# A change to a kernel

A Trainium2 kernel in raw Bass. Each change is traced through the code before it is run; then its result is given, and at the end why.

## The inputs

From the reference program:

~~~python
D_MODEL = 1024
BATCH = 1
SEQ = 256
DEPTH = 2
HEAD_DIM = 64
CHUNK = 64
FOX_HEADS = 4
FOX_BLOCK = 128
GLA_HEADS = 4
GLA_LOWRANK = 16
GLA_TAU = 16.0
RET_HEADS = 4
ROPE_THETA = 10000.0
SSD_HEADS = 8
SSD_GROUPS = 2
SSD_STATE = 64
SSD_CONV = 4
SSD_INNER = SSD_HEADS * HEAD_DIM
SSD_CONV_CH = SSD_INNER + 2 * SSD_GROUPS * SSD_STATE
FOX_W = FOX_HEADS * HEAD_DIM
GLA_W = GLA_HEADS * HEAD_DIM
RET_W = RET_HEADS * HEAD_DIM
N_BRANCH = 4
FFN_HIDDEN = ((8 * D_MODEL + 3 * 256 - 1) // (3 * 256)) * 256
NORM_EPS = 1e-6
IN_SPLITS = (FOX_W, FOX_W, FOX_W, FOX_HEADS,
             GLA_W, GLA_W, GLA_W, GLA_LOWRANK, GLA_W,
             RET_W, RET_W, RET_W, RET_W,
             SSD_INNER, SSD_CONV_CH, SSD_HEADS,
             N_BRANCH * D_MODEL)
N_IN = sum(IN_SPLITS)
N_BRANCHES = 4
BRANCH_WIDTH = D_MODEL // N_BRANCHES
MOBA_HEADS = 4
MOBA_HEAD_DIM = BRANCH_WIDTH // MOBA_HEADS
MOBA_BLOCK = 256
MOBA_TOPK = 3
Q_BLOCK = 128
CONV_WIDTH = 3
DIFF_HEADS = 4
def setup_inputs(seed=0):
    out = dict(first_inputs(seed))
    for name, value in second_inputs(seed + 1).items():
        if name != "x":
            out[name + "_2"] = value
    return out
def setup_inputs(seed=0):
    import zlib
    import numpy as np
    out = dict(_drawn_inputs(seed))
    spreads = {}
    factors = {'fox_qn': 3.825,
     'fox_kn': 5.695,
     'gla_norm': 2.858,
     'ret_norm': 2.851,
     'ssd_conv_b': 3.059,
     'diff_lambda_2': 2.89,
     'ssd_norm': 2.985,
     'diff_subln_g_2': 3.668,
     'pool_scale_2': 2.999,
     'ffn_norm_g_2': 2.861}
    for name, (base, spread) in spreads.items():
        noise = np.random.default_rng([zlib.crc32(name.encode()), seed]).standard_normal(out[name].shape)
        drawn = base * np.exp(spread * noise) if base else spread * noise
        out[name] = jnp.asarray(drawn.astype(out[name].dtype))
    for name, factor in factors.items():
        out[name] = (out[name] * factor).astype(out[name].dtype)
    return out
~~~

## The kernel

This version passes the check below. Parts that the changes do not touch are left out, as marked.

~~~python
import math
from contextlib import ExitStack
import numpy as np
import concourse.bass as bass
from concourse import mybir
F32 = mybir.dt.float32
# ... lines 7 to 12 stand in the diff
P = 128
D = 1024
S = 256
KT = D // P
NT = S // P
# ... lines 18 to 25 left out
FB = 256
RAW = 6
# ... lines 28 to 37 left out
def constants():
    a = np.arange(P)
    j, t = a[:, None], a[None, :]
    parts = [
# ... lines 42 to 45 left out
        ("clamp", np.concatenate([(j <= t) * BIG, np.full((P, P), BIG), (j <= t) * BIG], 1)),
# ... lines 47 to 55 left out
    at = 0
# ... lines 57 to 61 left out
    return np.eye(P, dtype=np.float32)
# ... lines 63 to 99 left out
    at, out = 0, []
# ... lines 101 to 123 left out
def block_chunks(wa, wb, wd):
    J = wa.shape[1] // FB
# ... lines 126 to 177 left out
def program(nc, a, out, stop=99):
    ctx = ExitStack()
    with ctx:
# ... lines 181 to 186 left out
        def sb(name, shape, dtype=F32, at=None):
            size = int(np.prod(shape[1:])) * 4
            if at is None:
                at = top[0]
                top[0] += size + (-size) % 32
                assert top[0] <= base + room, (name, top[0] - base, room)
            return nc.alloc_sbuf_tensor_at(name, shape, dtype, offset=at)
        ring_at = top[0]
        raw = sb("raw", [P, RAW, 2048])
        lo = sb("w_lo", [P, RAW, 2048], F32R, at=ring_at)
# ... lines 197 to 200 left out
        u_at = top[0]
# ... lines 202 to 204 left out
        ghi = sb("ghi", [P, 2, NT, P], F32R, at=u_at)
        glo = sb("glo", [P, 2, NT, P], F32R, at=u_at + 2048)
        ghi2 = sb("ghi2", [P, 2, NT, P], F32R, at=u_at + 16384)
# ... lines 208 to 213 stand in the diff
        y = sb("y", [P, D], at=u_at + 11264)
        y_hi = sb("y_hi", [P, D], F32R, at=u_at + 11264)
        y_lo = sb("y_lo", [P, D], F32R, at=u_at + 28672)
# ... lines 217 to 335 left out
        bank = [ctx.enter_context(nc.psum_tensor(f"bank{i}", [P, 512], F32)) for i in range(8)]
# ... lines 337 to 341 left out
        def sem(name):
            return ctx.enter_context(nc.semaphore(name))
        full = [sem(f"bank_full{i}") for i in range(8)]
        free = [sem(f"bank_free{i}") for i in range(8)]
        raw_full = [sem(f"raw_full{i}") for i in range(RAW)]
        hi_ready = sem("hi_ready")
        lo_ready = sem("lo_ready")
        w_used = sem("w_used")
        half_done = sem("half_done")
        up_done = sem("branch_half_done")
        x_loaded, cst_loaded, par_loaded = sem("x_loaded"), sem("cst_loaded"), sem("par_loaded")
        narrow_rounded, narrow_split, glab_loaded = sem("narrow_rounded"), sem("narrow_split"), sem("glab_loaded")
        ident_loaded, bias_loaded = sem("ident_loaded"), sem("bias_loaded")
        par2_loaded, rows_out, bias_in, fgain_in, stored = (sem(n) for n in
            ("par2_loaded", "bias_rows_out", "bias_in", "final_gain_in", "stored"))
        narrow_loaded, tiles_set = sem("narrow_loaded"), sem("constant_tiles_set")
        tri_ready = sem("triangles_ready")
        strips_zeroed = sem("strips_zeroed")
        angles_ready, rot_ready, rates_ready = sem("angles_ready"), sem("rotary_ready"), sem("rates_ready")
        lam_summed, lam_exp = sem("lambda_sums"), sem("lambda_exp")
        first_in = [sem(f"first_weights_in{i}") for i in range(3)]
# ... lines 363 to 368 stand in the diff
        rows_gained = sem("rows_gained")
        pick_ready = sem("pick_ready")
        gather_hi = sem("gather_hi")
        normal_out, slots_zeroed, places_ready, slots_filled = (sem(n) for n in
            ("normal_rows_out", "slots_zeroed", "places_ready", "slots_filled"))
        pulsed = sem("pool_pulsed")
        rows_normal, root_ready = sem("rows_normal"), sem("final_root_ready")
        y_rounded, squared, base_ready, gained, inverse_ready, scaled = (sem(n) for n in
            ("last_rows_rounded", "final_squares", "final_base_ready", "final_columns_gained", "final_inverse_ready", "final_columns_scaled"))
        slot_in, xg_in, y_out, rows_back, x_summed = (sem(n) for n in
            ("slot_in", "gathered_rows_in", "expert_rows_out", "expert_rows_back", "x_summed"))
        moe_gain_in = sem("moe_gain_in")
        dve_link, act_link, pool_link = sem("vector_link"), sem("scalar_link"), sem("pool_link")
# ... lines 382 to 385 left out
                     moba_exp=4, moba_p=4, conv_in=1, dif_exp=8, dif_p=4, kq2_hi=4, y_split=1, d_ss=1, d_rstd=1, y_dif=1, y_conv=1,
                     y_hi_b=4, merged_b=8, whole_b=4, m_hi_b=4)
        T = {name: sem(name) for name in STEPS}
# ... lines 389 to 395 stand in the diff
        def up_banks(k, n, br):
            if k[0] == "mix1":
                return ((0, 1), (2, 3), (X[0], X[1]), (X[2], X[3]))[br]
# ... lines 399 to 408 left out
        def claim(key, *banks, streamed=False):
            for b in banks:
                uses[b] += 1
                USE[key, b] = uses[b]
                if not streamed:
                    fulls[b] += 1
                    FULL[key, b] = fulls[b]
# ... lines 416 to 425 left out
        for k in phases:
            XREADY.append(last_x)
            if k[0] == "norm":
                for i in range(4):
                    claim(k, X[i])
                continue
            CH[k] = c
            if k[0] in ("mix1", "mix2"):
# ... lines 434 to 446 left out
                if k[0] == "mix1":
                    for i in range(1, ny):
                        claim((k, "yT", i), X[i % 4])
                    for n in range(2):
                        for br in range(4):
                            claim((k, "up", n, br), *up_banks(k, n, br), streamed=True)
# ... lines 453 to 455 left out
                for i in range(4):
                    claim((k, "mT", i), mbank(k, i))
                claim((k, "out"), 0, 1, 2, 3, streamed=True)
                HALF[k, "out"] = len(HALF) + 1
                c += 2 * nb + ny + 4
                last_x = [(b, USE[(k, "out"), b] + 1) for b in range(4)]
            else:
                J = FFJ[k[0]]
                FFB[k] = ffb
                if k[0] == "moe":
                    claim((k, "logits"), X[0])
                    claim((k, "router"), X[0])
                    claim((k, "rank"), X[1])
                    claim((k, "gather"), 2, 3)
                    u0, f0 = list(uses), list(fulls)
                    for j in range(J):
                        claim((k, "U", j), j % 2, streamed=True)
                        if j == J - 1:
                            claim((k, "next"), 2, 3)
                        claim((k, "T", j), j % 2)
                    claim((k, "D"), X[0], X[1], streamed=True)
                    JU, JF = [m - n for m, n in zip(uses, u0)], [m - n for m, n in zip(fulls, f0)]
                    HALF[k, "last"] = len(HALF) + 1
                    claim((k, "turned"), X[2])
                    for b in (2, 3):
                        uses[b], fulls[b] = uses[b] - 1, fulls[b] - 1
                    claim((k, "scatter"), X[3], 2, 3, X[2])
                    c += 2
                else:
# ... lines 485 to 491 stand in the diff
                    ffb += 2 * J
                    last_x = [(b, USE[(k, "D"), b] + 1) for b in X]
        END = c
        READY = dict(zip(phases, XREADY))
# ... lines 496 to 501 stand in the diff
            return USE[key, b] + 1
        def fl(key, b):
            return FULL[key, b]
# ... lines 505 to 510 left out
        def branch_sem(k, j):
            return (w_used, CH[k] + 32 + j // 4 + 1) if j % 4 == 3 else (up_done, UPS[k, j])
# ... lines 513 to 516 left out
        def walk(eng, J, u0, tr, u1, dn, middle=None, late=lambda: None):
            u0(0, 0, 0)
            u1(0, 0, 1)
            u0(1, 0, 2)
            tr(0, 0)
            u1(1, 0, 3)
            dn(0, 0, 4)
            n = (J - 3) // 2
            def blocks(first, end):
                with eng.Fori(first, end) as it:
                    for j in (1, 2):
                        u0(j + 1, it, 2 + 3 * j)
                        tr(j, it)
                        u1(j + 1, it, 3 + 3 * j)
                        dn(j, it, 4 + 3 * j)
            if middle is None:
                blocks(0, n)
            else:
                blocks(0, n // 2)
                middle()
                blocks(n // 2, n)
            for j in range(1 + 2 * n, J - 1):
                u0(j + 1, 0, 2 + 3 * j)
                tr(j, 0)
                u1(j + 1, 0, 3 + 3 * j)
                dn(j, 0, 4 + 3 * j)
            late()
            tr(J - 1, 0)
            dn(J - 1, 0, 3 * J - 1)
        def job_walk(eng, J, first, last, u0, tr, u1, dn, behind, late, after=lambda j: None):
# ... lines 547 to 584 left out
        def _(sp):
            def fetch_first():
                for i in range(4):
                    w = slice(512 * i, 512 * i + 512)
                    sp.dma_start(raw[:, 0, w], a["wdense"][0][:, w]).then_inc(first_in[i] if i < 3 else raw_full[0], 16)
                sp.dma_start(wsm[:, :, :, :].rearrange("p l k n -> p (l k n)"), a["narrow"]).then_inc(narrow_loaded, 16)
                sp.dma_start(gw2[0:16, :, :], a["gla_w2"].rearrange("l r n -> r l n")).then_inc(narrow_loaded, 16)
            def fetch(c, src, e=0, per=0):
# ... lines 593 to 598 stand in the diff
                if c == 2:
                    sp.dma_start(cst[:, :], a["cst"]).then_inc(cst_loaded, 16)
                if c == 0:
# ... lines 602 to 607 stand in the diff
            def job(e, expert, before):
                for o in range(per):
                    fetch(c0 - 1 + o, chunk(before, per - 1) if o == 1 else chunk(expert, max(o - 1, 0)), e, per)
            for n in range(per - 1):
                fetch(c0 + n, a["wexpert"][0, n])
            sp.wait_ge(routed, 1)
            nj = sp.value_load(jobs_i[0:1, MORE + 1:MORE + 2], min_val=NE, max_val=NE + MORE)
            with sp.Fori(1, NE) as e:
                job(e, e, e - 1)
            with sp.If(nj > NE):
                with sp.Fori(NE, nj) as e:
                    before, expert = (sp.value_load(jobs_i[0:1, bass.ds(e - NE + i, 1)], min_val=0, max_val=NE - 1) for i in range(2))
                    job(e, expert, before)
            before = sp.value_load(jobs_i[0:1, bass.ds(nj - NE, 1)], min_val=0, max_val=NE - 1)
            fetch(c0 - 1, chunk(before, per - 1), nj, per)
            for t in range(NT):
                for n in (1, 0):
                    if n == 1:
                        sp.wait_ge(norm_h, t + 1)
                    else:
                        sp.wait_ge(scaled, t + 1)
                    sp.dma_start(out[t * P:t * P + P, n * 512:n * 512 + 512], hrow[:, t, n * 512:n * 512 + 512]).then_inc(stored, 16)
            sp.wait_ge(stored, 16 * 2 * NT)
        @block.tensor
        def _(pe):
            mm = nc.tensor.matmul
            ident = ident_t[:, :]
            def tr(dst, src):
                return nc.tensor.transpose(dst, src, ident)
            def gemm_half(banks, c, k0, start, stop, it=0, middle=lambda: None):
                s, h = c % RAW, c % HI
# ... lines 639 to 688 left out
            def transposes_to(key, b, srcs):
                pe.wait_ge(free[b], use(key, b))
                for i, src in enumerate(srcs):
                    last = tr(bank[b][:, i * P:(i + 1) * P], src)
                last.then_inc(full[b], 1)
# ... lines 694 to 702 left out
            def next_norm(k):
                if k in NEXT and NEXT[k][2] != "moe":
                    norm(NEXT[k], (0, 1))
# ... lines 706 to 710 left out
            def values_across(key, b, pblk, v0, pairs=2):
# ... lines 712 to 715 left out
                last.then_inc(full[b], 1)
            def scores(hs, cols, lhs, rhs, start, done):
                for n, (a, b) in enumerate(((0, 0), (1, 0), (0, 1))):
                    for h in hs:
                        last = mm(bank[X[h]][:, cols], lhs(h, a), rhs(h, b), start=start and n == 0, stop=n == 2 and (start or done))
                        if n == 2 and done:
                            last.then_inc(full[X[h]], 1)
# ... lines 723 to 892 left out
            def attend2(k, pos):
# ... lines 894 to 958 left out
                elif pos in (16, 21):
                    b, key = X[2], (k, f"dy{0 if pos == 16 else 1}")
                    pe.wait_ge(free[b], use(key, b))
                    for t in range(NT):
                        last = tr(bank[b][:, t * S:t * S + P], oT2[:, t * P:t * P + P])
                    last.then_inc(full[b], 1)
            def mixer(k):
# ... lines 966 to 971 left out
                def branch_pair(br):
# ... lines 973 to 979 left out
                    for n in range(2):
                        banks = up_banks(k, n, br)
                        for b in banks:
                            pe.wait_ge(free[b], use((k, "up", n, br), b))
# ... lines 984 to 996 left out
                def branches():
                    c = c0 + 2 * nb
                    for j in range(4 * ny):
# ... lines 1000 to 1004 left out
                        if starts:
                            for b in banks:
                                pe.wait_ge(free[b], use((k, "up", n, br), b))
# ... lines 1008 to 1022 left out
                for pos in range(2 * nb):
                    n, half = divmod(pos, 2)
                    banks = [gbank(n, t, k) for t in range(NT)]
                    if half == 0:
                        for b in banks:
                            pe.wait_ge(free[b], use((k, "gemm", n), b))
                    gemm_half(banks, c0 + pos_step(k, pos), 4 * half, half == 0, half == 1,
                              middle=(lambda: rest_of_norm(k)) if pos == 0 else (lambda: merged_columns(0)) if not first and pos == 25 else lambda: None)
# ... lines 1031 to 1035 left out
                    if pos == 1 and k == phases[1]:
                        b = X[3]
                        pe.wait_ge(bias_loaded, 16 * 3)
                        pe.wait_ge(free[b], use("bias_rows", b))
                        mm(bank[b][0:8, 0:384], tab[0:33, :], onehot[0:33, :], start=True, stop=True).then_inc(full[b], 1)
# ... lines 1041 to 1056 left out
                for b in range(4) if first else range(2):
                    pe.wait_ge(free[b], use((k, "out"), b))
                def other_columns():
                    for b in (2, 3):
                        pe.wait_ge(free[b], use((k, "out"), b))
                for i in range(4):
                    pe.wait_ge(free[mbank(k, i)], ev((k, "mT", i), mbank(k, i)))
                    gemm_rows((0, 1, 2, 3), c, lambda kk, t: (mhi[:, 2 * i + kk, t * P:t * P + P], mlo[:, 2 * i + kk, t * P:t * P + P]),
                              i == 0, i == 3, by_half=i == 3, by_columns=i == 0 and not first,
                              middle=(lambda: next_norm(k)) if i == 3 else (lambda: merged_columns(1)) if i == 1
                              else other_columns if i == 0 and not first else lambda: None)
                    c += 1
            def feed_forward(k, J):
                c0 = CH[k]
                def up(j, it, c, half):
                    if j == 0:
                        for i in (2, 3) if half else (0,):
                            pe.wait_ge(free[X[i]], ev(("norm", k[1], k[0]), X[i]))
# ... lines 1075 to 1103 stand in the diff
            def gather(k):
                pe.wait_ge(rows_gained, NT)
                pe.wait_ge(pick_ready, 1)
                for i in range(2):
                    b = 2 + i
                    pe.wait_ge(free[b], use((k, "gather"), b))
# ... lines 1110 to 1113 left out
                    last.then_inc(full[b], 1)
            def scatter(k, J, nj):
                last = nj - 1
                def turned():
                    b = X[2]
                    pe.wait_ge(pick_ready, 2)
                    pe.wait_ge(free[b], use((k, "turned"), b))
                    for t in range(NT):
                        done = tr(bank[b][:, t * P:t * P + P], pick_g[:, t, :])
                    done.then_inc(full[b], 1)
                def spread(n):
# ... lines 1125 to 1127 left out
                    for b, t, half in SCATTER:
                        if half == n:
                            pe.wait_ge(free[b], use((k, "scatter"), b) + JU[b] * last)
                            mm(bank[b][:, :], pick_t[:, t, :], y_hi[:, n * 512:n * 512 + 512], start=True, stop=False)
                            mm(bank[b][:, :], pick_t[:, t, :], y_lo[:, n * 512:n * 512 + 512], start=False, stop=True).then_inc(full[b], 1)
# ... lines 1133 to 1155 left out
            def expert_job(k, J, e, first, last):
                c0, per = CH[k] - 1, 3 * J
                def up(j, it, c, half):
                    b = j % 2
                    if half == 0:
                        pe.wait_ge(free[b], use((k, "U", j), b) + 2 * it + JU[b] * e)
                    if j == 0:
                        pe.wait_ge(free[2 + half], ev((k, "gather"), 2 + half) + JU[2 + half] * e)
                    s, h = (c0 + c) % RAW, (c0 + c) % HI
                    pe.wait_ge(lo_ready, c0 + c + 1 + 6 * it + per * e)
                    for m in range(4):
                        kt, w = 4 * half + m, slice(m * 512, m * 512 + 512)
                        mm(bank[b][:, :], xhi[:, kt, 0:P], hi[:, h, w], start=kt == 0, stop=False)
                        mm(bank[b][:, :], xlo[:, kt, 0:P], hi[:, h, w], start=False, stop=False)
                        last = mm(bank[b][:, :], xhi[:, kt, 0:P], lo[:, s, w], start=False, stop=kt == KT - 1)
                    last.then_inc(w_used, 1)
                def next_rows():
                    pe.wait_ge(xg_in, 16 * e + 16)
                    for i in range(2):
                        b = 2 + i
                        pe.wait_ge(free[b], use((k, "next"), b) + JU[b] * e)
                        for m in range(4):
                            last = tr(bank[b][:, m * P:m * P + P], xg[:, (4 * i + m) * P:(4 * i + m + 1) * P])
                        last.then_inc(full[b], 1)
                def turn(j, it):
                    b = j % 2
                    if last and j == J - 1:
                        return
                    turn_block(j, it)
                def turn_block(j, it):
                    b = j % 2
                    pe.wait_ge(free[b], use((k, "T", j), b) + 2 * it + JU[b] * e)
                    tr(bank[b][:, 0:P], gprod[:, 0, 0:P])
                    tr(bank[b][:, P:2 * P], gprod[:, 0, P:2 * P]).then_inc(full[b], 1)
                def down(j, it, c):
                    if j == 0:
                        for b in (X[0], X[1]):
                            pe.wait_ge(free[b], use((k, "D"), b) + JU[b] * e)
# ... lines 1194 to 1198 left out
            for k, ready in zip(phases, XREADY):
# ... lines 1200 to 1206 left out
                else:
# ... lines 1208 to 1216 left out
                    last.then_inc(full[b], 1)
# ... lines 1218 to 1236 left out
        def _(act):
# ... lines 1238 to 1242 left out
            def go(dst, src, f, **kw):
                return nc.scalar.activation(dst, src, f, **kw)
# ... lines 1245 to 1350 left out
            def work1(k, pos):
# ... lines 1352 to 1422 left out
                elif pos == 20:
# ... lines 1424 to 1426 left out
                    go(kq[:, 0], E[:, 4:6, :], ACT.Copy).then_inc(T["kq_hi"], 1)
# ... lines 1428 to 1444 left out
            def work2(k, pos):
# ... lines 1446 to 1448 left out
                if pos in (2, 10):
                    key = (k, "aqk" if pos == 2 else "dqk")
                    for i, scale in ((0, 1.0), (2, 0.125 if pos == 2 else 32 ** -0.5)):
                        b = X[1 if i == 0 else 0]
                        wait_full(key, b)
                        go(kq2[:, i].rearrange("p a b -> p (a b)"), bank[b][:, :], ACT.Copy, scale=scale).then_inc(T["kq2_hi"], 1)
# ... lines 1455 to 1479 left out
            def round_y(k, i):
# ... lines 1481 to 1487 left out
                for j in range(2):
                    kt = 2 * i + j
                    src = ybT[:, j, :] if straight else bank[b][:, j * 256:j * 256 + 256]
# ... lines 1491 to 1532 left out
            def feed_forward(k, J):
                c0 = CH[k]
                def up_done(j, it, c):
                    conv(c0 + c + 2, it)
                    for t in range(NT):
                        act.wait_ge(w_used, c0 + c + 1 + 6 * it)
# ... lines 1539 to 1547 stand in the diff
                    b = 2 + i
                    act.wait_ge(full[b], fl((k, "gather"), b) + JF[b] * e)
                    go(xhi[:, 4 * i:4 * i + 4, 0:P], bank[b][:, :].rearrange("p (m n) -> p m n", m=4), ACT.Copy).then_inc(gather_hi, 1)
            def rows_done(k, J, o, e, by_half=False, halves=(0, 1)):
                for n in halves:
                    if by_half and n == 0:
                        act.wait_ge(half_done, HALF[k, "last"])
                    else:
                        act.wait_ge(w_used, CH[k] - 1 + o + 1 + 3 * J * e)
                    if by_half:
                        go(y_hi[:, n * 512:n * 512 + 512], bank[X[n]][:, :], ACT.Copy).then_inc(y_rounded, 1)
                    else:
                        go(y[:, n * 512:n * 512 + 512], bank[X[n]][:, :], ACT.Copy).then_inc(free[X[n]], 1)
            def expert_job(k, J, e, first, last):
                c0, per = CH[k] - 1, 3 * J
                def down(j, it, c):
                    if not (last and j == J - 2):
                        conv(c0 + c + 2, it, e, per)
                def up_done(j, it, c):
# ... lines 1567 to 1570 left out
                    go(silu[:, 0, :], bank[j % 2][:, 0:FB], ACT.Silu).then_inc(silu_done, 1)
                def turn(j, it):
                    b = j % 2
                    act.wait_ge(full[b], fl((k, "T", j), b) + it + JF[b] * e)
                    go(ghi[:, :, j % 2, :], bank[b][:, 0:FB].rearrange("p (a b) -> p a b", a=2), ACT.Copy).then_inc(ghi_done, 1)
                    if j == 0 and not first:
                        rows_done(k, J, 1, e, halves=(1,))
                job_walk(act, J, first, last, lambda j, it, c: conv(c0 + c + 2, it, e, per), turn, up_done, down, lambda: None, lambda: gathered(k, e + 1))
# ... lines 1579 to 1592 left out
            for k, ready in zip(phases, XREADY):
# ... lines 1594 to 1600 left out
                else:
                    def normalised(t):
                        act.wait_ge(rows_gained, t + 1)
                        go(hnorm[:, t, :], hrow[:, t, :], ACT.Copy, scale=nstat[:, 4 + t:5 + t]).then_inc(rows_normal, 1)
# ... lines 1605 to 1623 left out
                    for t in range(NT):
                        act.wait_ge(gained, t + 1)
                        act.wait_ge(inverse_ready, t + 1)
                        go(hrow[:, t, 0:512], hrow[:, t, 0:512], ACT.Copy, scale=inverse2[:, t:t + 1]).then_inc(scaled, 1)
# ... lines 1628 to 1630 left out
        def _(dve):
# ... lines 1632 to 1637 left out
            def conv(c, it=0, eo=0, per=0):
# ... lines 1639 to 1641 left out
                V.tensor_tensor(lo[:, c % RAW, :], raw[:, c % RAW, :], hi[:, c % HI, :].bitcast(F32),
                                ALU.subtract).then_inc(lo_ready, 1)
            def conv_first(i):
# ... lines 1645 to 1649 left out
                V.tensor_tensor(lo[:, 0, w], raw[:, 0, w], hi[:, 0, w].bitcast(F32), ALU.subtract).then_inc(first_lo if i < 3 else lo_ready, 1)
            def lo_tiles(b, hi_sem, hi_val, i, gain, row=lambda kt, part: (xhi, xlo)[part][:, kt, :]):
                dve.wait_ge(hi_sem, hi_val)
                for j in range(2):
                    kt = 2 * i + j
                    src = bank[b][:, j * 256:j * 256 + 256]
# ... lines 1656 to 1761 left out
            def convolve(k, i):
# ... lines 1763 to 1765 left out
                src = [bank[b][:, j * 256:j * 256 + 256] for j in range(2)]
# ... lines 1767 to 1785 left out
            def split_kq(k, key, n, i, b, scale=None):
                dve.wait_ge(T["kq_hi"], at("kq_hi", k[1], n))
                h, src = kq[:, i].rearrange("p a b -> p (a b)").bitcast(F32), bank[b][:, :]
# ... lines 1789 to 2031 left out
            def mixer(k):
# ... lines 2033 to 2044 left out
                def last_sums(n):
                    dve.wait_ge(T[added], at(added, l, 4 * n + 4 if first else 2 * n + 6))
                    for t in range(NT):
                        b = up_banks(k, n, 3)[t]
                        dve.wait_ge(free[b], ev((k, "up", n, 3), b))
                        m = u[:, t, n * 512:n * 512 + 512]
                        V.tensor_tensor(m, m, gates[:, t, 3072 + n * 512:3072 + n * 512 + 512], ALU.add).then_inc(T[name], 1)
                def split_merged(half):
                    for i in (2 * half, 2 * half + 1):
                        b, done = mbank(k, i), "m_hi" if first else "m_hi_b"
                        dve.wait_ge(T[done], at(done, l, i + 1))
                        V.scalar_tensor_tensor(out=mlo[:, 2 * i:2 * i + 2, :], in0=bank[b][:, :].rearrange("p (j t) -> p j t", j=2), scalar=0.5,
                                               in1=mhi[:, 2 * i:2 * i + 2, :].bitcast(F32), op0=ALU.mult, op1=ALU.subtract).then_inc(free[b], 1)
# ... lines 2058 to 2113 left out
            def feed_forward(k, J):
                c0, f0 = CH[k], FFB[k]
                def down(j, it, c):
                    if j < J - 1:
                        conv(c0 + c + 2, it)
                def up_done(j, it, c):
                    conv(c0 + c + 2, it)
# ... lines 2121 to 2126 stand in the diff
                    for t in range(NT):
# ... lines 2128 to 2135 stand in the diff
                    last = V.tensor_scalar(pick[:, t, :], C("slots"), jobpos[:, t, 0:1], nstat[:, 4 + t:5 + t], ALU.is_equal, ALU.mult)
                last.then_inc(pick_ready, 1)
            def pick_last(k, e):
# ... lines 2139 to 2145 left out
            def gathered(k, e, halves=(0, 1)):
                for i in halves:
                    b, rows = 2 + i, slice(4 * i, 4 * i + 4)
                    dve.wait_ge(gather_hi, 2 * e + i + 1)
                    V.tensor_tensor(xlo[:, rows, 0:P], bank[b][:, :].rearrange("p (m n) -> p m n", m=4),
                                    xhi[:, rows, 0:P].bitcast(F32), ALU.subtract).then_inc(free[b], 1)
            def scattered(k, e):
                dve.wait_ge(x_summed, 4 * NT)
                for n in range(2):
                    half = slice(n * 512, n * 512 + 512)
                    dve.wait_ge(y_rounded, n + 1)
                    V.tensor_tensor(y_lo[:, half], bank[X[n]][:, :], y_hi[:, half].bitcast(F32), ALU.subtract).then_inc(free[X[n]], 1)
# ... lines 2158 to 2160 left out
                for b, t, n in BY_ROWS:
                    half = slice(n * 512, n * 512 + 512)
                    dve.wait_ge(full[b], fl((k, "scatter"), b) + JF[b] * e)
# ... lines 2164 to 2174 left out
            def expert_job(k, J, e, first, last):
                c0, per, f0 = CH[k] - 1, 3 * J, FFB[k]
                def down(j, it, c):
# ... lines 2178 to 2187 left out
                def up_done(j, it, c):
# ... lines 2189 to 2196 left out
                    V.tensor_tensor(gprod[:, 0, :], bank[j % 2][:, FB:2 * FB], silu[:, 0, :], ALU.mult).then_inc(free[j % 2], 1)
                    if last and j == J - 1:
                        V.tensor_tensor(*halves[1], ALU.subtract).then_inc(lo_ready, 1)
                def turn(j, it):
                    dve.wait_ge(ghi_done, f0 + j + 1 + 2 * it + J * e)
                    V.tensor_tensor(glo[:, :, j % 2, :], bank[j % 2][:, 0:FB].rearrange("p (a b) -> p a b", a=2),
                                    ghi[:, :, j % 2, :].bitcast(F32), ALU.subtract).then_inc(free[j % 2], 1)
# ... lines 2204 to 2361 left out
        def _(pool):
            G = nc.gpsimd
# ... lines 2364 to 2368 left out
            def load(dst, src):
                pool.dma_start(dst, src).then_inc(par2_loaded, 16)
# ... lines 2371 to 2375 left out
            def mix1(k):
                l, c0 = k[1], CH[k]
                G.memset(zs[:, :, :, :].bitcast(F32), 0.0).then_inc(strips_zeroed, 1)
                if l == 0:
# ... lines 2380 to 2385 left out
                    G.tensor_copy(strip_one[:, 0:3], C("strip")).then_inc(tri_ready, 1)
                for n in (3, 4):
                    for t in range(NT):
                        pool.wait_ge(free[gbank(n, t)], ev((k, "gemm", n), gbank(n, t)))
                if l == 0:
                    pool.wait_ge(rot_ready, 1)
                for t in range(NT):
# ... lines 2393 to 2396 left out
                    G.tensor_tensor(t0, x1, cs, ALU.mult)
                    G.tensor_tensor(t1, x2, sn, ALU.mult)
                    link(G.tensor_tensor(t2, x1, sn, ALU.mult))
                    link(G.tensor_tensor(x1, t0, t1, ALU.subtract))
                    link(G.tensor_tensor(t0, x2, cs, ALU.mult))
                    last = G.tensor_tensor(x2, t2, t0, ALU.add)
# ... lines 2403 to 2406 left out
                for r in range(2):
                    for t in range(NT):
                        xs = u[:, t, U1["xbc"] + 256 * r:U1["xbc"] + 256 * r + 256].rearrange("p (h d) -> p h d", d=HD)
                        last = G.tensor_tensor(dx[:, r, t, :].rearrange("p (h d) -> p h d", d=HD), xs,
                                               heads8[:, l, 8 + 4 * r:12 + 4 * r].unsqueeze(2).to_broadcast([P, 4, HD]), ALU.mult)
                    last.then_inc(T["ssd_dx"], 1)
            def merge(k):
                l, first = k[1], k[0] == "mix1"
                name = "merged" if first else "merged_b"
                for n, br in ((0, 1), (0, 2), (1, 1), (1, 2)) if first else ((0, 1), (1, 1), (0, 2), (1, 2)):
                    for t in range(NT):
                        b0, b = up_banks(k, n, 0)[t], up_banks(k, n, br)[t]
                        if br == 1:
                            pool.wait_ge(free[b0], ev((k, "up", n, 0), b0))
                        else:
                            pool.wait_ge(T[name], at(name, l, (4 if first else 2) * n + t + 1))
# ... lines 2423 to 2428 stand in the diff
                pool.dma_start(normal_rows.rearrange("(t p) d -> p t d", p=P), hnorm[:, :, :]).then_inc(normal_out, 16)
                pool.wait_ge(slots_zeroed, 16 + 16 * MORE)
                pool.wait_ge(places_ready, 1)
# ... lines 2432 to 2437 left out
                def fetch_rows(e):
                    pool.dma_start(slot_i[:, :], slot_rows[bass.ds(e * P, P), 0:1]).then_inc(slot_in, 16)
                    pool.wait_ge(slot_in, 16 * e)
                    G.tensor_tensor(pulse[:, 1:2], pulse[:, 0:1], pulse[:, 0:1], ALU.add).then_inc(pulsed, 1)
                    pool.indirect_dma_start(xg[:, :], None, normal_rows, bass.IndirectOffsetOnAxis(slot_i[:, 0:1], 0)).then_inc(xg_in, 16)
                def job(e, first, last):
# ... lines 2444 to 2449 left out
                    if last:
                        G.tensor_tensor(pulse[:, 1:2], pulse[:, 0:1], pulse[:, 0:1], ALU.add).then_inc(pulsed, 1)
                    else:
                        if not first:
                            for b in (2, 3):
                                pool.wait_ge(full[b], fl((k, "next"), b) + JF[b] * (e - 1))
# ... lines 2456 to 2464 left out
                for b, t, n in SCATTER[0:NT]:
                    pool.wait_ge(free[b], ev((k, "scatter"), b) + JU[b] * (nj - 1))
                    G.tensor_tensor(hrow[:, t, 0:512], x[:, t, 0:512], fgain[:, 0:512], ALU.mult).then_inc(gained, 1)
            for k, ready in zip(phases, XREADY):
# ... lines 2469 to 2476 left out
                elif k[0] == "norm" and k[2] == "moe":
# ... lines 2478 to 2480 left out
                    for t in range(NT):
                        G.tensor_tensor(hrow[:, t, :], x[:, t, :], mgain[:, :], ALU.mult).then_inc(rows_gained, 1)
                    G.memset(pulse[:, :], 0.0)
                    G.memset(back[0][:, 0, :], 0.0)
                    link(G.memset(zero_i[:, :], 0))
# ... lines 2486 to 2491 left out
                    for b, v in ready:
                        pool.wait_ge(free[b], v)
                    pool.dma_start(glab[:, :], a["gla_b"][k[1]].partition_broadcast(P)).then_inc(glab_loaded, 16)
# ... lines 2495 to 2500 stand in the diff
                        pool.wait_ge(full[X[2]], fl((k, "dy1"), X[2]))
                        pool.dma_start(mgain[:, :], a["ffn_norm_g_2"][k[1]].partition_broadcast(P)).then_inc(moe_gain_in, 16)
FFJ = {"ffn1": FH1 // FB, "ffn2": FH1 // FB, "moe": FH2 // FB}
# ... lines 2504 to 2536 left out
~~~

## The check

Each version is built for the chip and then run in the instruction-level simulator with its race detector on. The run must end, and the outputs must be finite and agree with the reference within bounds. A version can fail by a data race, a semaphore race, a deadlock, NaN or inf, wrong values, a read of memory that it has not written, or a refusal by the build. The simulator fills memory that was never written with NaN and refuses most reads of bytes that still belong to an earlier tile.

## Change 1, to the kernel above

~~~diff
--- before.py
+++ after.py
@@ -7,6 +7,7 @@
 F32R = mybir.dt.float32r
 I32 = mybir.dt.int32
 U32 = mybir.dt.uint32
+U16 = mybir.dt.uint16
 ALU = mybir.AluOpType
 ACT = mybir.ActivationFunctionType
 AX = mybir.AxisListType.X
@@ -208,6 +209,9 @@
         glo2 = sb("glo2", [P, 2, NT, P], F32R, at=u_at + 16384 + 2048)
         silu = sb("silu", [P, NT, FB], at=u_at + 4096)
         gprod = sb("gprod", [P, NT, FB], at=u_at + 6144)
+        planes = sb("planes", [P, NT, 2 * FB], U16, at=u_at + 12288)
+        planes_t = sb("planes_t", [P, NT, 4, P], U16, at=u_at + 14336)
+        gturn = sb("gturn", [P, NT, 2, P], at=u_at + 28672)
         pick = sb("pick", [P, NT, P], at=u_at + 8192)
         pick_g = sb("pick_g", [P, NT, P], at=u_at + 9216)
         pick_t = sb("pick_t", [P, NT, P], F32R, at=u_at + 10240)
@@ -363,6 +367,8 @@
         first_hi, first_lo = sem("first_weights_hi"), sem("first_weights_lo")
         norm_rstd, norm_h, norm_hi = sem("norm_rstd"), sem("norm_rows"), sem("norm_hi")
         silu_done, ghi_done = sem("silu_done"), sem("gated_hi")
+        planes_out, planes_in = sem("planes_out"), [sem(f"planes_in{t}") for t in range(NT)]
+        gturn_ready, glo_done = sem("gated_turned"), sem("gated_lo")
         route_m, route_e = sem("route_max"), sem("route_exp")
         chosen_ready, routed = sem("chosen_ready"), sem("routed")
         router_rounded, router_split = sem("router_rounded"), sem("router_split")
@@ -389,7 +395,7 @@
         def at(name, l, n=1):
             return l * STEPS[name] + n
         uses, fulls = [0] * 8, [0] * 8
-        USE, FULL, CH, FFB, HALF = {}, {}, {}, {}, {}
+        USE, FULL, CH, FFB, HALF, TURN = {}, {}, {}, {}, {}, {}
         UPS = {}
         def gbank(n, t, k=None):
             return 2 * ((n + (k is not None and k[0] == "mix2")) % 2) + t
@@ -485,7 +491,9 @@
                     for j in range(J):
                         for t in range(NT):
                             claim((k, "U", j), 2 * (j % 2) + t, streamed=True)
-                            claim((k, "T", j), 2 * (j % 2) + t)
+                            if j == J - 1:
+                                claim((k, "T", j), 2 * (j % 2) + t)
+                    TURN[k] = len(TURN) * NT * (J - 1)
                     claim((k, "D"), *X, streamed=True)
                     HALF[k, "D"] = len(HALF) + 1
                     c += 3 * J
@@ -496,6 +504,8 @@
         NEXT = dict(zip(phases, phases[1:]))
         def gated(j):
             return (ghi2, glo2) if j % 2 else (ghi, glo)
+        def turn_no(k, j, t, it=0):
+            return TURN[k] + NT * j + t + 1 + 2 * NT * it
         def use(key, b):
             return USE[key, b]
         def ev(key, b):
@@ -593,6 +603,7 @@
                 if c >= RAW:
                     sp.wait_ge(w_used, c - RAW + 1 + per * e)
                 sp.dma_start(raw[:, c % RAW, :], src).then_inc(raw_full[c % RAW], 16)
+            TURNS = {CH[k] + (1 if j == 0 else 3 * j): (k, j) for k in TURN for j in range(FFJ[k[0]] - 1)}
             for t in range(NT):
                 sp.dma_start(x[:, t, :], a["x"][0, t * P:t * P + P, :]).then_inc(x_loaded, 16)
             for c in range(END - 2):
@@ -602,6 +613,11 @@
                     fetch_first()
                 else:
                     fetch(c, a["wdense"][c])
+                    if c - RAW in TURNS:
+                        k, j = TURNS[c - RAW]
+                        for t in range(NT):
+                            sp.wait_ge(planes_out, turn_no(k, j, t))
+                            sp.dma_start_transpose(planes_t[:, t], planes[:, t, :]).then_inc(planes_in[t], 16)
             c0, per = END - 2, 3 * FFJ["moe"]
             def chunk(expert, n):
                 return a["wexpert"][bass.ds(expert, 1), n].rearrange("a p n -> (a p) n")
@@ -1075,29 +1091,30 @@
                     banks = [gbank(j, t) for t in range(NT)]
                     if half == 0:
                         for b in banks:
-                            pe.wait_ge(free[b], use((k, "U", j), b) + 2 * it)
+                            pe.wait_ge(free[b], use((k, "U", j), b) + it)
                     gemm_half(banks, c0 + c, 4 * half, half == 0, half == 1, it,
                               middle=(lambda: rest_of_norm(k)) if j == 0 and half == 0 else lambda: None)
-                def turn(j, it):
-                    if j < J - 1:
-                        turn_block(j, it)
-                def turn_block(j, it):
+                def turn_last():
+                    j = J - 1
                     for t in range(NT):
                         b = gbank(j, t)
-                        pe.wait_ge(free[b], use((k, "T", j), b) + 2 * it)
+                        pe.wait_ge(free[b], use((k, "T", j), b))
                         tr(bank[b][:, 0:P], gprod[:, t, 0:P])
                         tr(bank[b][:, P:2 * P], gprod[:, t, P:2 * P]).then_inc(full[b], 1)
                 def down(j, it, c):
                     if j == 0:
                         for b in X:
                             pe.wait_ge(free[b], use((k, "D"), b))
-                    for t in range(NT):
-                        b = gbank(j, t)
-                        pe.wait_ge(free[b], ev((k, "T", j), b) + 2 * it)
+                    if j < J - 1:
+                        pe.wait_ge(glo_done, turn_no(k, j, NT - 1, it))
+                    else:
+                        for t in range(NT):
+                            b = gbank(j, t)
+                            pe.wait_ge(free[b], ev((k, "T", j), b))
                     gh, gl = gated(j)
                     gemm_rows(X, c0 + c, lambda kk, t: (gh[:, kk, t, :], gl[:, kk, t, :]), j == 0, j == J - 1, it, by_half=j == J - 1,
-                              middle=lambda: turn_block(J - 1, 0) if j == J - 2 else next_norm(k) if j == J - 1 else None)
-                walk(pe, J, lambda j, it, c: up(j, it, c, 0), turn, lambda j, it, c: up(j, it, c, 1), down)
+                              middle=lambda: turn_last() if j == J - 2 else next_norm(k) if j == J - 1 else None)
+                walk(pe, J, lambda j, it, c: up(j, it, c, 0), lambda j, it: None, lambda j, it, c: up(j, it, c, 1), down)
             def finite_products(widths):
                 for n in widths:
                     mm(bank[X[3]][:, 0:n], C("ones"), cst[:, 0:n], start=True, stop=True)
@@ -1539,9 +1556,14 @@
                         go(silu[:, t, :], bank[gbank(j, t)][:, 0:FB], ACT.Silu, scale=nstat[:, 4 + t:5 + t]).then_inc(silu_done, 1)
                 def turn(j, it):
                     for t in range(NT):
-                        b = gbank(j, t)
-                        act.wait_ge(full[b], fl((k, "T", j), b) + it)
-                        go(gated(j)[0][:, :, t, :], bank[b][:, 0:FB].rearrange("p (a b) -> p a b", a=2), ACT.Copy).then_inc(ghi_done, 1)
+                        if j < J - 1:
+                            act.wait_ge(gturn_ready, turn_no(k, j, t, it))
+                            src = gturn[:, t]
+                        else:
+                            b = gbank(j, t)
+                            act.wait_ge(full[b], fl((k, "T", j), b))
+                            src = bank[b][:, 0:FB].rearrange("p (a b) -> p a b", a=2)
+                        go(gated(j)[0][:, :, t, :], src, ACT.Copy).then_inc(ghi_done, 1)
                 walk(act, J, lambda j, it, c: conv(c0 + c + 2, it) if c else None, turn, up_done, lambda j, it, c: conv(c0 + c + 2, it))
             def gathered(k, e):
                 for i in range(2):
@@ -2121,6 +2143,8 @@
                     for t in range(NT):
                         b = gbank(j, t)
                         dve.wait_ge(silu_done, f0 + 2 * j + t + 1 + 4 * it)
+                        if j > 0:
+                            dve.wait_ge(planes_out, turn_no(k, j - 1, t, it))
                         V.scalar_tensor_tensor(out=gprod[:, t, :], in0=bank[b][:, FB:2 * FB], scalar=nstat[:, 4 + t:5 + t],
                                                in1=silu[:, t, :], op0=ALU.mult, op1=ALU.mult).then_inc(free[b], 1)
                 def turn(j, it):
@@ -2128,8 +2152,11 @@
                         b = gbank(j, t)
                         dve.wait_ge(ghi_done, f0 + 2 * j + t + 1 + 4 * it)
                         gh, gl = gated(j)
-                        V.tensor_tensor(gl[:, :, t, :], bank[b][:, 0:FB].rearrange("p (a b) -> p a b", a=2),
-                                        gh[:, :, t, :].bitcast(F32), ALU.subtract).then_inc(free[b], 1)
+                        if j < J - 1:
+                            V.tensor_tensor(gl[:, :, t, :], gturn[:, t], gh[:, :, t, :].bitcast(F32), ALU.subtract).then_inc(glo_done, 1)
+                        else:
+                            V.tensor_tensor(gl[:, :, t, :], bank[b][:, 0:FB].rearrange("p (a b) -> p a b", a=2),
+                                            gh[:, :, t, :].bitcast(F32), ALU.subtract).then_inc(free[b], 1)
                 walk(dve, J, lambda j, it, c: conv(c0 + c + 2, it), turn, up_done, down)
             def pick_first():
                 for t in range(NT):
@@ -2423,6 +2450,18 @@
                         pool.wait_ge(free[b], ev((k, "up", n, br), b))
                         m = u[:, t, n * 512:n * 512 + 512]
                         G.tensor_tensor(m, m, gates[:, t, br * 1024 + n * 512:br * 1024 + n * 512 + 512], ALU.add).then_inc(T[name], 1)
+            def turn_blocks(k):
+                for j in range(FFJ[k[0]] - 1):
+                    for t in range(NT):
+                        b = gbank(j, t)
+                        pool.wait_ge(free[b], ev((k, "U", j), b))
+                        G.tensor_copy(planes[:, t, :].rearrange("p (h n) -> p h n", h=2),
+                                      gprod[:, t, :].bitcast(U16).rearrange("p (n h) -> p h n", h=2)).then_inc(planes_out, 1)
+                    for t in range(NT):
+                        pool.wait_ge(planes_in[t], 16 * (turn_no(k, j, t) - t - 1) // NT + 16)
+                        if TURN[k] + j > 0:
+                            pool.wait_ge(glo_done, turn_no(k, j, t) - NT)
+                        G.tensor_copy(gturn[:, t].rearrange("p m n -> p (m n)").bitcast(U16).rearrange("p (m n h) -> p m n h", m=2, h=2), planes_t[:, t].rearrange("p (h m) n -> p m n h", h=2)).then_inc(gturn_ready, 1)
             def expert_jobs(k):
                 pool.dma_start(fgain[:, :], a["final_norm_g_2"].partition_broadcast(P)).then_inc(fgain_in, 16)
                 pool.wait_ge(rows_normal, NT)
@@ -2495,6 +2534,8 @@
                 elif k[0] == "mix1":
                     mix1(k)
                     merge(k)
+                elif k in TURN:
+                    turn_blocks(k)
                 elif k[0] == "mix2":
                     merge(k)
                     if k[1] == L1 - 1 and ("moe", k[1]) in phases:
~~~

### Trace

1. The diff, hunk by hunk.
 - `U16` is added.
 - `planes` is u_at+12288..14336, `planes_t` is 14336..16384, `gturn` is 28672..30720.
 - New semaphores are `planes_out`, `planes_in[0..1]`, `gturn_ready`, `glo_done`.
 - A dict `TURN` is added. Dense FFNs claim "T" only for j = J-1.
 - `turn_no` gives TURN + 2j + t + 1 + 4·it.
 - SP builds `TURNS` and issues two transposes per block behind `fetch(c)` when `c - RAW` is a key.
 - PE waits `+ it` on "U"; only block J-1 is turned on PE; `down` waits `glo_done`.
 - ACT rounds from `gturn` for j < J-1, from the bank for J-1.
 - DVE's gprod write waits `planes_out` of j-1; its turn subtracts from `gturn` and increments `glo_done`.
 - Pool gets `turn_blocks`, called for `k in TURN`.

2. Sizes. `planes` is 2·512·2 = 2048 bytes and `planes_t` 2·4·128·2 = 2048; they end exactly where `ghi2` starts (16384). `gturn` is 2·2·128·4 = 2048. `gprod` ends at 8192. The overlaps with `y` (11264..15360) and `y_lo` (28672) concern the expert phase. Offsets are multiples of 32. Tiles in the omitted lines 202-204 and 217-335 cannot be compared.

3. Bank counts. Does the removed "T" claim leave every wait right? Take banks 0,1 with value u before the phase. U0 gets u+1, U2 u+2, U4 u+3, up to U10 at u+6, then T10 at u+7 (J = 2816/256 = 11, if FH1 is FFN_HIDDEN). Each U is released once, by DVE's `scalar_tensor_tensor(...).then_inc(free[b], 1)`; the turn's release remains only in the `else` for J-1. In the loop, u0(j+1) advances two blocks per trip, thus one use per bank: `+ it` is right. T10 waits u+7, after U10's release, and `down(10)` waits u+8, after the split of T10. The "T" full count is one per bank, and ACT uses `fl(...)` without `it`. The counts close.

4. Loop numbers. n = (11-3)//2 = 4, so j = 1..8 are looped and j = 9 unrolled, which makes the Python tests `j == J - 2` and `j < J - 1` valid. Middle trip it = 2, j = 1 with TURN = 0: `turn_no(k,1,1,2)` = 2+1+1+8 = 12, and real block 5, t = 1 is 10+2 = 12. Up_done(2,it) waits turn_no(1,t,it): block 5 before gprod of 6. The next dense phase starts at TURN = 20 because `len(TURN)` is evaluated before the insertion; J is equal for ffn1 and ffn2 by `FFJ`.

5. SP order. u1(0) is chunk 1 and u1(j) is chunk 3j, matching the key. Block 0 is issued after fetch of chunk 7, block 1 after 9, block 9 after 33, which is the first chunk of the following phase. Could this deadlock? Fetch 3j+6 waits `w_used` for chunk 3j only. Block j then needs gprod(j), reached on DVE after turn(j-1), whose transpose was issued at chunk 3j+3 (or 7 for j = 1). The convs before up_done(j) need at most chunk 3j+1, and up_done's own conv needs 3j+2; both are fetched earlier. PE needs glo(j-1) only at dn(j-1), chunk 3j+1, after u1(j). For j = 0, dn(0)'s conv needs chunk 6, before 7. If a mixer follows ffn1, its many chunks keep the key 27+6 inside `range(END - 2)`. No cycle.

6. PE's `turn_last` sits in dn(9), behind u1(10). U10's gprod needs `planes_out` of block 9 and DVE turn(9), hence the transpose of block 9. Dn(9) itself waits `glo_done` of 9 before its middle, so nothing waits backward.

7. Pool and DMA semaphores. `16 * (turn_no(k, j, t) - t - 1) // NT + 16` is 16·(TURN + 2j)/2 + 16: j = 0 gives 16, j = 9 gives 160, the second phase starts at 176. Each `planes_in[t]` has one transpose in flight, because Pool waits it before it makes the next planes. So the Trainium skill's hazard from "05-dma-engines" of two DMAs sharing one semaphore is absent: each slot has its own and the full 16 is waited. All transposes issue from SP, one stream, so the page's silent corruption between two transposing streams does not arise.

8. WAR on `planes` and `planes_t`. Pool rewrites `planes[:, t]` for j+1 after `planes_in[t]` for j. The DMA rewrites `planes_t[:, t]` after `planes_out` of j+1, an increment on a Pool copy issued after both gturn copies of j. Does that copy's completion cover the earlier ones? By the Trainium skill's "GPSIMD Engine Reference", each core starts N+1 when it has finished its share of N, and completion needs all eight cores; N's share is then done everywhere. Closed.

9. `gturn` reuse: Pool waits `glo_done >= turn_no - NT`, block j-1 of the same t. DVE's subtract there follows `ghi_done`, so ACT's read is done too. Phase two's j = 0 waits 21-2 = 19, block 9 of the previous phase; TURN+j = 0 skips only the first. RAW: ACT waits `gturn_ready`, and DVE waits ACT's `ghi_done`. Closed.

10. Removed order: `full[b]` of T(j) used to tell ACT that dn(j-2) had read ghi/glo of this parity. Now gturn_ready(j) comes from gprod(j), from silu(j), which waits `w_used` for u1(j). PE issues dn(j-2) before u0(j) and u1(j), and the Trainium skill says MATMULs complete in program order. Both slots are free. `silu` reuse: silu(j+1) follows ACT's turn(j), which implies gprod(j) was written. `gprod` reuse: DVE waits `planes_out` of j-1; PE reads only block J-1. Closed.

11. Data mapping. `planes[n, h*256+c]` holds half h of gprod[n,c]. The transpose puts column m'·128+p of row n at `planes_t[p, m', n]`, with m' = 2h+m. Pool writes half h of gturn[p,m,n], so gturn[p,m,n] = gprod[n,128m+p], the layout PE's two transposes gave. A U16 copy passing through fp32 is exact below 2^24. Low half is h = 0 on both sides.

12. Legality. The Trainium skill asks for a 2-byte type, partitions a multiple of 16, 32-byte alignment, SBUF destination and HWDGE: U16, 128, aligned, SBUF, SP. Pool's operands are all SBUF, with at most partition plus three dims. Whether the builder takes a 3-D output `[P, 4, P]` from an SBUF source is not shown; the Trainium skill does not say.

13. Phase edges. Pool's first planes write waits U0's release, behind the norm and the mixer's output products. The next mixer's writes follow the norm of x, behind all dn. Pool's phase loop places `turn_blocks` before the following phases' loads, none of which feed the current FFN in printed lines.

14. Weighing. No printed line yields a fault. The riskiest access is the DMA write of `planes_t`, closed by `planes_out` on the following Pool copy; residual risk is hidden aliasing in the u area and the transpose's operand form. The forecast is that the version passes.

Verdict before the run: it passes the check (chance of passing: 77 in 100).

### Result

The version passed the check. It also gave the right result on a Trainium2 chip.

## Why change 1 passed

A near version read memory that it had not written, or went out of bounds:

~~~text
RuntimeError: Attempt to read data for sbuf tensor gprod_h_63 (id: 21) accessed memory that's potentially conflicting with
  - gprod_62 (line 194, 
~~~

From that version to this one:

~~~diff
--- before.py
+++ after.py
@@ -210,9 +210,7 @@
         silu = sb("silu", [P, NT, FB], at=u_at + 4096)
         gprod = sb("gprod", [P, NT, FB], at=u_at + 6144)
-        gprod_h = sb("gprod_h", [P, NT, FB, 2], U16, at=u_at + 6144)
         planes = sb("planes", [P, NT, 2 * FB], U16, at=u_at + 12288)
         planes_t = sb("planes_t", [P, NT, 4, P], U16, at=u_at + 14336)
         gturn = sb("gturn", [P, NT, 2, P], at=u_at + 28672)
-        gturn_h = sb("gturn_h", [P, NT, 2, P, 2], U16, at=u_at + 28672)
         pick = sb("pick", [P, NT, P], at=u_at + 8192)
         pick_g = sb("pick_g", [P, NT, P], at=u_at + 9216)
@@ -2459,10 +2457,10 @@
                         pool.wait_ge(free[b], ev((k, "U", j), b))
                         G.tensor_copy(planes[:, t, :].rearrange("p (h n) -> p h n", h=2),
-                                      gprod_h[:, t].rearrange("p n h -> p h n")).then_inc(planes_out, 1)
+                                      gprod[:, t, :].bitcast(U16).rearrange("p (n h) -> p h n", h=2)).then_inc(planes_out, 1)
                     for t in range(NT):
                         pool.wait_ge(planes_in[t], 16 * (turn_no(k, j, t) - t - 1) // NT + 16)
                         if TURN[k] + j > 0:
                             pool.wait_ge(glo_done, turn_no(k, j, t) - NT)
-                        G.tensor_copy(gturn_h[:, t], planes_t[:, t].rearrange("p (h m) n -> p m n h", h=2)).then_inc(gturn_ready, 1)
+                        G.tensor_copy(gturn[:, t].rearrange("p m n -> p (m n)").bitcast(U16).rearrange("p (m n h) -> p m n h", m=2, h=2), planes_t[:, t].rearrange("p (h m) n -> p m n h", h=2)).then_inc(gturn_ready, 1)
             def expert_jobs(k):
                 pool.dma_start(fgain[:, :], a["final_norm_g_2"].partition_broadcast(P)).then_inc(fgain_in, 16)
~~~

The most fragile place is the name under which Pool reads the gated product. DVE writes it with `V.scalar_tensor_tensor(out=gprod[:, t, :], ...)`. Pool then needs its 16-bit halves, and it takes them with `gprod[:, t, :].bitcast(U16).rearrange("p (n h) -> p h n", h=2)`, a view of the same tensor. The writer and the reader therefore share one allocation.

The near version read `gprod_h`, a second `sb` tensor at `u_at + 6144`. No line wrote those bytes under that name. Its message names both tensors: the read of `gprod_h_63` met bytes "potentially conflicting with" `gprod_62`. The rule comes from the message and from the stated check, which refuses most reads of bytes that still belong to an earlier tile.

The output side differs in the same way. `gturn_h` was written by Pool while ACT and DVE read `gturn`, so it would likely have been refused next (not run alone). Both addresses are unchanged between the versions, so the near version's fault is likely the checker's alone; its chip run is not run.

The order of the two accesses rests on `pool.wait_ge(free[b], ev((k, "U", j), b))`, since the product's write increments `free[b]`.

The trace in hindsight. The forecast was right. Steps 7 to 9 carry the ordering, and the recount agrees: `planes_in[t]` is waited at 16, then 160 for block 9, then 176, and `glo_done` at 19 for the second phase's first block.

The trace never asked whether `gprod` and `gturn` are read under the name that wrote them. Step 11 followed the bitcast only for layout, so the near version's fault was passed by.

Step 2's aliasing and step 13's phase edges rested on left-out lines, and step 3's J = 11 on an assumed `FH1`. The pass settles step 12's doubt about the transpose's operand form; the chip run, which gave the right result, shows no harm from hidden overlaps.

To carry over. When a change to raw Bass reinterprets a tensor's bytes in another dtype, check that the read is a `bitcast` view of the tensor that was written, since the simulator refused a second tensor placed at the same offset.
